# A change to a kernel

A Trainium2 kernel in Tile. Each change is traced through the code before it is run; then its result is given, and at the end why.

## The inputs

From the reference program:

~~~python
D_MODEL = 1024
BATCH = 1
SEQ = 2048
DEPTH = 1
GLA_HEADS = 4
GLA_WIDTH = 512
GLA_DV = GLA_WIDTH // GLA_HEADS
GLA_DK = GLA_DV // 2
GLA_KEY = GLA_HEADS * GLA_DK
GATE_RANK = 16
GATE_NORMALIZER = 16.0
GLA_CHUNK = 64
SG_GROUPS = 4
SG_WIDTH = 512
SG_CH = SG_WIDTH // SG_GROUPS
SG_CHUNK = 128
MIX_WIDTH = GLA_WIDTH + SG_WIDTH
D_FF = -(-8 * D_MODEL // (3 * 256)) * 256
NORM_EPS = 1e-5
W_Q = GLA_KEY
W_K = GLA_KEY
W_V = GLA_WIDTH
W_GLR = GATE_RANK
W_GOUT = GLA_WIDTH
W_SU = SG_WIDTH
W_SV = SG_WIDTH
IN_COLS = W_Q + W_K + W_V + W_GLR + W_GOUT + W_SU + W_SV
SPLITS = (W_Q,
          W_Q + W_K,
          W_Q + W_K + W_V,
          W_Q + W_K + W_V + W_GLR,
          W_Q + W_K + W_V + W_GLR + W_GOUT,
          W_Q + W_K + W_V + W_GLR + W_GOUT + W_SU)
kernel_name = "gla_sgu_parallel_hybrid_block"
_first_inputs = setup_inputs
_narrow_inputs = setup_inputs
~~~

The reference program's inputs, by name, type and shape:

~~~text
x: float32 [1, 2048, 1024]
norm1_w: float32 [1, 1024]
w_in: float32 [1, 1024, 2576]
w_gate_up: float32 [1, 16, 256]
b_gate_up: float32 [1, 256]
gla_norm_w: float32 [1, 128]
sg_ln_w: float32 [1, 4, 128]
sg_ln_b: float32 [1, 4, 128]
sg_w_s: float32 [1, 4, 128, 128]
sg_b_s: float32 [1, 4, 128]
w_out: float32 [1, 1024, 1024]
norm2_w: float32 [1, 1024]
w_ffn_gate: float32 [1, 1024, 2816]
w_ffn_up: float32 [1, 1024, 2816]
w_ffn_down: float32 [1, 2816, 1024]
final_norm_w: float32 [1024]
~~~

## The kernel

This version passes the check below. Parts that the changes do not touch are left out, as marked.

~~~python
from contextlib import ExitStack
import concourse.bass as bass
import concourse.tile as tile
from concourse import mybir
from concourse.masks import make_identity
from concourse._compat import with_exitstack
F32 = mybir.dt.float32
F32R = mybir.dt.float32r
I32 = mybir.dt.int32
BF16 = mybir.dt.bfloat16
AF = mybir.ActivationFunctionType
ALU = mybir.AluOpType
P = 128
D = 1024
T = 2048
NB = 512
TT = NB // P
KD = D // P
HEADS = 4
DK = 64
DV = 128
RANK = 16
CH = 64
DFF = 2816
NF = DFF // P
EPS = 1e-5
C_V, C_GLR, C_GOUT, C_SU, C_SV = 512, 1024, 1040, 1552, 2064
@with_exitstack
def hybrid_block(ctx, tc, x, norm1_w, w_in, w_gate_up, b_gate_up, gla_norm_w, sg_ln_w, sg_ln_b,
                 sg_w_s, sg_b_s, w_out, norm2_w, w_ffn_gate, w_ffn_up, w_ffn_down, final_norm_w, out):
    nc = tc.nc
    x2, o2 = x[0], out[0]
    w_in, w_out, w_g, w_u, w_d = w_in[0], w_out[0], w_ffn_gate[0], w_ffn_up[0], w_ffn_down[0]
    const = ctx.enter_context(tc.tile_pool(name="const", bufs=1))
    big = ctx.enter_context(tc.tile_pool(name="big", bufs=16))
    rawp = ctx.enter_context(tc.tile_pool(name="rawp", bufs=3))
    wp = ctx.enter_context(tc.tile_pool(name="wp", bufs=8))
    nwp = ctx.enter_context(tc.tile_pool(name="nwp", bufs=2))
    tp = ctx.enter_context(tc.tile_pool(name="tp", bufs=7))
    sm = ctx.enter_context(tc.tile_pool(name="sm", bufs=4))
    psp = ctx.enter_context(tc.tile_pool(name="psp", bufs=8, space=bass.MemoryType.PSUM))
    dram = ctx.enter_context(tc.tile_pool(name="dram", bufs=1, space=bass.MemoryType.DRAM))
    def ps():
        return psp.tile([P, 512], F32, name="ps", tag="ps")
    def bigt(dt, name):
        return big.tile([P, 4, 512], dt, name=name, tag="big")
    def tpt(name, dt=F32):
        return tp.tile([P, 512], dt, name=name, tag="tp")
    def f32(ap):
        return ap.bitcast(F32)
    bg = []
    def tick():
        for g in list(bg):
            if next(g, bg) is bg:
                bg.remove(g)
    def finish(g):
        while g in bg:
            if next(g, bg) is bg:
                bg.remove(g)
    def start(g):
        bg.append(g)
        return g
    half = const.tile([P, 4], F32, name="half")
    nc.vector.memset(half, -0.5)
    ident = const.tile([P, P], F32, name="ident")
    make_identity(nc, ident)
    def norm_w(w):
        t = nwp.tile([P, D], F32, name="nw", tag="nw")
        nc.sync.dma_start(t, w.partition_broadcast(P))
        return t
    def split(hi, lo, src):
        nc.scalar.copy(hi, src)
        nc.vector.tensor_tensor(lo, src, f32(hi), ALU.subtract)
    def view(pool, dt, name, a, b):
        t = pool.tile([P, 1024], dt, name=name, tag="slot")
        return t[:, :a * b].rearrange("p (a b) -> p a b", b=b)
    def load_w(srcs, a, b):
        raw = view(rawp, F32, "raw", a, b)
        o = 0
        for s in srcs:
            nc.sync.dma_start(raw[:, :, o:o + s.shape[2]], s)
            o += s.shape[2]
        hi, lo = view(wp, F32R, "whi", a, b), view(wp, F32R, "wlo", a, b)
        split(hi, lo, raw)
        return hi, lo
    def mm3(o, l, r, first, last):
        (lh, ll), (rh, rl) = l, r
        nc.tensor.matmul(o, lhsT=ll, rhs=rh, start=first, stop=False)
        nc.tensor.matmul(o, lhsT=lh, rhs=rl, start=False, stop=False)
        nc.tensor.matmul(o, lhsT=lh, rhs=rh, start=False, stop=last)
    def rsq(dst, ss, n, k):
        nc.vector.tensor_scalar(dst, ss, 1.0 / n, EPS, ALU.mult, ALU.add)
        nc.gpsimd.tensor_tensor(dst, dst, half[:, :k], ALU.pow)
    def row_rstd(src):
        junk = tp.tile([P, D], BF16, name="junk", tag="tp")
        st = sm.tile([P, 2], F32, name="st")
        nc.scalar.activation(junk, src, AF.Square, accum_out=st[:, 0:1])
        rsq(st[:, 1:2], st[:, 0:1], D, 1)
        return st[:, 1:2]
    class Act:
        def __init__(self, nk, name):
            self.nk = nk
            n = (nk + 3) // 4
            self.hi = [bigt(F32R, f"{name}h{i}") for i in range(n)]
            self.lo = [bigt(F32R, f"{name}l{i}") for i in range(n)]
        def __call__(self, k, a=0, b=NB):
            return self.hi[k // 4][:, k % 4, a:b], self.lo[k // 4][:, k % 4, a:b]
        def row(self, k, n=1):
            s = slice(k % 4, k % 4 + n)
            return self.hi[k // 4][:, s, :], self.lo[k // 4][:, s, :]
        def put(self, i, t, src):
            s = slice(t * P, (t + 1) * P)
            split(self.hi[i][:, :, s], self.lo[i][:, :, s], src.rearrange("p (a b) -> p a b", b=P))
    def row_tiles(u):
        return [u[t // 2].rearrange("p a b -> p (a b)")[:, (t % 2) * D:(t % 2 + 1) * D] for t in range(TT)]
    def norm_prep(src, w, xs=None):
        if xs is None:
            xs = rawp.tile([P, D], F32, name="xs", tag="slot")
        nc.vector.scalar_tensor_tensor(xs, src, row_rstd(src), w, ALU.mult, ALU.mult)
        return xs
    def norm_put(put, t, xs):
        for i in range(2):
            pt = ps()
            for k in range(4):
                nc.tensor.transpose(pt[:, k * P:(k + 1) * P], xs[:, (4 * i + k) * P:(4 * i + k + 1) * P], ident)
            put(i, t, pt)
    def dma_x(src, blk, ts=range(TT), hx=None):
        hx = hx or row_tiles([bigt(F32, f"hx{i}") for i in range(2)])
        for t in ts:
            r = blk * NB + t * P
            nc.sync.dma_start(hx[t], src[r:r + P, :])
        return hx
    def norm_rows(hx, put, w, xs=None):
        u = bigt(F32, "xsu").rearrange("p (c a) b -> p c (a b)", c=2)
        if xs is None:
            yield
            xs = norm_prep(hx[0], w, u[:, 0])
        for t in range(TT):
            nxt = norm_prep(hx[t + 1], w, u[:, (t + 1) % 2]) if t + 1 < TT else None
            yield
            norm_put(put, t, xs)
            xs = nxt
    def tok_load(w, col_list, k0, kk):
        return load_w([w[k0 * P:(k0 + kk) * P, c0:c0 + c].rearrange("(k p) c -> p k c", p=P) for c0, c in col_list], kk,
                      sum(c for _, c in col_list))
    def tok_group(w, col_list, act, ks=2, order=None, outer=False, done=None, before=None, ws=None, hook=None, pre=None):
        n = sum(c for _, c in col_list)
        order = order or list(range(0, act.nk, ks))
        acc = [None] * TT
        def load(k0):
            return tok_load(w, col_list, k0, min(ks, act.nk - k0))
        def products(t, k0, hi, lo):
            if acc[t] is None:
                acc[t] = ps()
            for j in range(hi.shape[1]):
                mm3(acc[t][:, :n], act(k0 + j, t * P, (t + 1) * P), (hi[:, j, :], lo[:, j, :]),
                    k0 == order[0] and j == 0, k0 == order[-1] and j == hi.shape[1] - 1)
        if outer:
            ws = ws or [load(k0) for k0 in order]
            for t in range(TT):
                for k0, (hi, lo) in zip(order, ws):
                    if hook:
                        hook(t, k0)
                    products(t, k0, hi, lo)
                done(t, acc[t])
                tick()
        else:
            for k0 in order:
                if before and k0 in before:
                    finish(before[k0])
                hi, lo = pre.pop(k0) if pre and k0 in pre else load(k0)
                for t in range(TT):
                    products(t, k0, hi, lo)
                    if k0 == order[-1]:
                        done(t, acc[t])
                tick()
    def col_load(w, c0):
        return [load_w([w[k0 * P:(k0 + 4) * P, c0:c0 + 2 * P].rearrange("(k p) c -> p k c", p=P)], 4, 2 * P) for k0 in (0, 4)]
    def col_pair(ws, act, a=0, b=NB):
        acc = [ps(), ps()]
        for i, (hi, lo) in enumerate(ws):
            for k in range(4):
                for c in range(2):
                    cs = slice(c * P, (c + 1) * P)
                    mm3(acc[c][:, :b - a], (hi[:, k, cs], lo[:, k, cs]), act(4 * i + k, a, b), i + k == 0, i == 1 and k == 3)
            tick()
        return acc
    hx = dma_x(x2, 0, [0])
    n1w = norm_w(norm1_w[0])
    xs0 = norm_prep(hx[0], n1w)
    first_cols = [(C_SV, 256), (C_GLR, RANK)]
    first_w = [tok_load(w_in, first_cols, k0, min(3, KD - k0)) for k0 in range(0, KD, 3)]
    dma_x(x2, 0, range(1, TT), hx)
    nT = Act(KD, "nT")
    g_n1 = norm_rows(hx, nT.put, n1w, xs0)
    next(g_n1)
    next(g_n1)
    start(g_n1)
    gnw = const.tile([P, DV], F32, name="gnw")
    nc.sync.dma_start(gnw, gla_norm_w[0].partition_broadcast(P))
    carry = const.tile([P, NB // CH, CH], F32, name="carry")
    nc.vector.memset(carry, 1.0)
    nc.vector.memset(carry[:, :, 0:1], 0.0)
    ones = tpt("ones")[:, :P]
    nc.vector.memset(ones, 1.0)
    keep = const.tile([P, P], F32, name="keep")
    nc.gpsimd.affine_select(keep, ones, [[1, P]], ALU.is_ge, 0.0, base=0, channel_multiplier=-1)
    nc.vector.memset(keep[0:CH, CH:P], 0.0)
    keep_i = keep.bitcast(I32)
    hd = dram.tile([T, D], F32, name="hd")
    ad = [dram.tile([7, NF // 2, P, NB], F32, name=f"ad{i}") for i in range(2)]
    td = dram.tile([4, NF // 2, P, 512], F32, name="td")
    bd = dram.tile([2, P, 4, NB], F32, name="bd")
    LR = 96
    wup = const.tile([LR, 2 * P], F32R, name="wup")
    glr = const.tile([P, TT, LR], F32, name="glr")
    nc.gpsimd.memset(glr, 0.0)
    wsT = const.tile([P, 4, P], F32, name="wsT")
    sgb = const.tile([P, 4, P], F32, name="sgb")
    cols = const.tile([P, 6], F32, name="cols")
    bgc, lnwc = cols[:, 0:2], cols[:, 2:6]
    def constants():
        wraw = tpt("wupraw")
        nc.gpsimd.memset(wraw[:LR, :2 * P], 0.0)
        for r in range(3):
            nc.sync.dma_start(wraw[32 * r:32 * r + RANK, :2 * P], w_gate_up[0])
        nc.scalar.copy(wup, wraw[:LR, :2 * P])
        nc.vector.tensor_tensor(wup[64:LR], wraw[64:LR, :2 * P], f32(wup[64:LR]), ALU.subtract)
        vecs = tpt("vecs")[:6, :P]
        nc.sync.dma_start(vecs[0:2], b_gate_up.rearrange("o (t p) -> (o t) p", p=P))
        nc.sync.dma_start(vecs[2:6], sg_ln_w[0])
        lnb_bc = tp.tile([P, 4, P], F32, name="lnb_bc", tag="tp")
        bs_bc = tp.tile([1, 4, P], F32, name="bs_bc", tag="tp")
        nc.sync.dma_start(lnb_bc, sg_ln_b[0].partition_broadcast(P))
        nc.sync.dma_start(bs_bc, sg_b_s[0].unsqueeze(0))
        raws = []
        for i in range(2):
            wraw = tpt("wraw").rearrange("p (a b) -> p a b", b=P)
            for j in range(2):
                nc.sync.dma_start(wraw[:, 2 * j], sg_w_s[0, 2 * i + j])
                nc.gpsimd.affine_select(wraw[:, 2 * j + 1], wraw[:, 2 * j], [[-1, P]], ALU.is_ge, 0.0, base=0, channel_multiplier=1)
                raws.append(wraw[:, 2 * j + 1])
        yield
        pv = ps()
        nc.tensor.transpose(pv[:, :6], vecs, ident[:6, :6])
        nc.vector.tensor_copy(cols, pv[:, :6])
        pw = ps()
        for g in range(4):
            nc.tensor.transpose(pw[:, g * P:(g + 1) * P], raws[g], ident)
        nc.vector.tensor_copy(wsT, pw.rearrange("p (a b) -> p a b", b=P))
        yield
        pb = ps()
        for g in range(4):
            o = pb[:, g * P:(g + 1) * P]
            nc.tensor.matmul(o, lhsT=lnb_bc[:, g, :], rhs=wsT[:, g, :], start=True, stop=False)
            nc.tensor.matmul(o, lhsT=ones[0:1, :], rhs=bs_bc[:, g, :], start=False, stop=True)
        nc.vector.tensor_copy(sgb, pb.rearrange("p (a b) -> p a b", b=P))
    def down_sums():
        for j in range(NF // 2):
            raw, t = bigt(F32, "wdraw"), bigt(F32, "wdt")
            for c in range(2):
                nc.sync.dma_start(raw[:, 2 * c:2 * c + 2].rearrange("p l d -> p (l d)"), w_d[(2 * j + c) * P:(2 * j + c + 1) * P, :])
            b11, b12, b21, b22 = (raw[:, i] for i in range(4))
            nc.vector.tensor_tensor(t[:, 0], b12, b11, ALU.subtract)
            nc.vector.tensor_tensor(t[:, 1], b22, t[:, 0], ALU.subtract)
            nc.vector.tensor_tensor(t[:, 2], b22, b12, ALU.subtract)
            nc.vector.tensor_tensor(t[:, 3], b21, t[:, 1], ALU.subtract)
            nc.sync.dma_start(td[:, j].rearrange("m p d -> p m d"), t)
            for _ in range(4):
                yield
    start(constants())
    start(down_sums())
    def mix(blk, nT, first_w, s0, s1):
        sv = bigt(F32, "sv")
        glrT = tp.tile([LR, NB], F32R, name="glrT", tag="tp")
        def first_done(t, acc):
            g = glr[:, t]
            hi = sm.tile([P, RANK], F32R, name="glrhi")
            nc.scalar.copy(hi, acc[:, 256:256 + RANK])
            nc.vector.tensor_copy(g[:, 0:RANK], f32(hi))
            nc.vector.tensor_copy(g[:, 64:64 + RANK], f32(hi))
            nc.vector.tensor_tensor(g[:, 32:32 + RANK], acc[:, 256:256 + RANK], f32(hi), ALU.subtract)
            nc.scalar.activation(sv[:, t, 0:256], acc[:, 0:256], AF.Gelu)
            start(glr_put(t, g))
        def glr_put(t, g):
            yield
            pg = ps()
            nc.tensor.transpose(pg[:LR, :P], g, ident)
            nc.vector.tensor_copy(glrT[:, t * P:(t + 1) * P], pg[:LR, :P])
        tok_group(w_in, first_cols, nT, ks=3, outer=blk == 0, done=first_done, ws=first_w)
        eu = bigt(F32, "eu")
        eu2 = bigt(F32, "eu2")
        eb, ei, ee = eu[:, 0:2], eu[:, 2:4], eu2[:, 0:2]
        kend = eu2[:, 2:4].rearrange("p a (c b) -> p (a c) b", b=2 * P).rearrange("p t (a b) -> p t a b", b=P)
        dec = sm.tile([P, 2, NB // CH], F32, name="dec", bufs=2)
        def decay():
            yield
            pks = [ps(), ps()]
            for p in range(2):
                nc.tensor.matmul(pks[p], lhsT=wup[:, p * P:(p + 1) * P], rhs=glrT, start=True, stop=True)
            for p in range(2):
                pk = pks[p]
# ... lines 303 to 307 left out
                nc.scalar.activation(ab, ab, AF.Ln, bias=1.0)
                nc.vector.tensor_tensor(la, la, ab, ALU.subtract)
                nc.vector.tensor_tensor_scan(bc, carry.rearrange("p c t -> p (c t)"), la, 0.0, ALU.mult, ALU.add)
                bc3 = bc.rearrange("p (c t) -> p c t", t=CH)
                nc.vector.tensor_tensor(la.rearrange("p (c t) -> p c t", t=CH), bc3[:, :, CH - 1:CH].to_broadcast([P, NB // CH, CH]), bc3, ALU.subtract)
                nc.scalar.activation(eb[:, p, :], bc, AF.Exp, scale=1.0 / 16.0)
                nc.scalar.activation(ei[:, p, :], bc, AF.Exp, scale=-1.0 / 16.0)
                nc.scalar.activation(ee[:, p, :], la, AF.Exp, scale=1.0 / 16.0)
                nc.vector.tensor_copy(dec[:, p, :], eb[:, p, :].rearrange("p (c t) -> p c t", t=CH)[:, :, CH - 1])
        g_dec = start(decay())
        ak = col_pair(col_load(w_in, 256), nT)
        finish(g_dec)
        for p in range(2):
            nc.vector.tensor_tensor(ei[:, p, :], ak[p], ei[:, p, :], ALU.mult)
            nc.vector.tensor_tensor(ee[:, p, :], ak[p], ee[:, p, :], ALU.mult)
        aq = col_pair(col_load(w_in, 0), nT)
        for p in range(2):
            nc.vector.scalar_tensor_tensor(eb[:, p, :], aq[p], DK ** -0.5, eb[:, p, :], ALU.mult, ALU.mult)
        qd, kinv = eb, ei
        v = bigt(F32, "v")
        def kend_put():
            yield
            for t in range(TT):
                pt = ps()
                for p in range(2):
                    nc.tensor.transpose(pt[:, p * P:(p + 1) * P], ee[:, p, t * P:(t + 1) * P], ident)
                nc.vector.tensor_copy(kend[:, t], pt[:, :2 * P].rearrange("p (a b) -> p a b", b=P))
                yield
        g_kend = start(kend_put())
        tok_group(w_in, [(C_V, 512)], nT, done=lambda t, acc: nc.scalar.copy(v[:, t, :], acc))
        finish(g_kend)
        stu = bigt(F32, "stu").rearrange("p a (b c) -> p (a b) c", c=2 * DV)
        states = [s0] + [stu[:, i].rearrange("p (a b) -> p a b", b=DV) for i in range(2 * TT - 1)] + [s1]
        scu = bigt(F32, "scu")
        scs = [scu[:, t].rearrange("p (h a b) -> p h a b", a=2, b=P) for t in range(TT)]
        nc.gpsimd.memset(scu, 0.0)
        def chunks():
            for t in range(TT):
                pu = [ps(), ps()]
                for c in range(2):
                    rows = slice(c * CH, (c + 1) * CH)
                    for h in range(HEADS):
                        p, hh = h // 2, h % 2
                        nc.tensor.matmul(pu[c][hh * DK:(hh + 1) * DK, p * DV:(p + 1) * DV],
                                         lhsT=kend[rows, t, p, hh * DK:(hh + 1) * DK],
                                         rhs=v[rows, t, h * DV:(h + 1) * DV], start=True, stop=True)
                for c in range(2):
                    state, new = states[2 * t + c:2 * t + c + 2]
                    for p in range(2):
                        nc.vector.scalar_tensor_tensor(new[:, p, :], state[:, p, :], dec[:, p, 2 * t + c:2 * t + c + 1],
                                                       pu[c][:, p * DV:(p + 1) * DV], ALU.mult, ALU.add)
                pq = [ps(), ps()]
                for p in range(2):
                    for hh in range(2):
                        nc.tensor.matmul(pq[hh][:, p * P:(p + 1) * P],
                                         lhsT=kinv[hh * DK:(hh + 1) * DK, p, t * P:(t + 1) * P],
                                         rhs=qd[hh * DK:(hh + 1) * DK, p, t * P:(t + 1) * P], start=True, stop=True)
                for hh in range(2):
                    nc.vector.copy_predicated(scs[t][:, hh], keep_i.unsqueeze(1).to_broadcast([P, 2, P]),
                                              pq[hh][:, :2 * P].rearrange("p (a b) -> p a b", b=P))
                yield
        g_chunks = start(chunks())
        tok_group(w_in, [(C_SV + 256, 256)], nT, ks=4,
                  done=lambda t, acc: nc.scalar.activation(sv[:, t, 256:512], acc[:, :256], AF.Gelu))
        def sv_norm():
            for t in range(TT):
                st = sm.tile([P, 4, 6], F32, name="bst")
                mv = sm.tile([P, 4, 2], F32, name="mv")
                rs = sm.tile([P, 4], F32, name="rs")
# ... lines 377 to 380 left out
                for g in range(4):
                    sl = sv[:, t, g * P:(g + 1) * P]
                    nc.vector.tensor_scalar(sl, sl, mv[:, g, 0:1], rs[:, g:g + 1], ALU.subtract, ALU.mult)
                yield
        g_svn = start(sv_norm())
        gw = bigt(F32, "gw")
        def gate_done(t, acc):
            nc.scalar.activation(gw[:, t, :], acc, AF.Silu)
            g3 = gw[:, t, :].rearrange("p (h e) -> p h e", e=DV)
            nc.vector.tensor_tensor(g3, g3, gnw.unsqueeze(1).to_broadcast([P, HEADS, DV]), ALU.mult)
        tok_group(w_in, [(C_GOUT, 512)], nT, done=gate_done)
        finish(g_chunks)
        finish(g_svn)
        mixT = Act(KD, "mixT")
        def attend():
            oms = []
            for t in range(TT + 2):
                if t >= 2:
                    pt = ps()
                    for h in range(HEADS):
                        nc.tensor.transpose(pt[:, h * P:(h + 1) * P], oms[t - 2][:, h * DV:(h + 1) * DV], ident)
                    mixT.put(0, t - 2, pt)
                if t >= TT:
                    yield
                    continue
                ss = sm.tile([P, HEADS], F32, name="ss")
                om, sq = tpt("om"), tpt("sq")
                oms.append(om)
                pos = [ps(), ps()]
                for p in range(2):
                    o = [pos[hh][:, p * DV:(p + 1) * DV] for hh in range(2)]
                    for hh in range(2):
                        h = 2 * p + hh
                        nc.tensor.matmul(o[hh], lhsT=scs[t][:, hh, p, :], rhs=v[:, t, h * DV:(h + 1) * DV], start=True, stop=False)
                    for c in range(2):
                        for hh in range(2):
                            nc.tensor.matmul(o[hh][c * CH:(c + 1) * CH],
                                             lhsT=qd[hh * DK:(hh + 1) * DK, p, t * P + c * CH:t * P + (c + 1) * CH],
                                             rhs=states[2 * t + c][hh * DK:(hh + 1) * DK, p, :], start=False, stop=True)
                for h in range(HEADS):
                    p, hh = h // 2, h % 2
                    nc.scalar.activation(sq[:, :DV], pos[hh][:, p * DV:(p + 1) * DV], AF.Square, accum_out=ss[:, h:h + 1])
                rsq(ss, ss, DV, HEADS)
                for h in range(HEADS):
                    p, hh = h // 2, h % 2
                    nc.vector.scalar_tensor_tensor(om[:, h * DV:(h + 1) * DV], pos[hh][:, p * DV:(p + 1) * DV], ss[:, h:h + 1],
                                                   gw[:, t, h * DV:(h + 1) * DV], ALU.mult, ALU.mult)
                yield
        g_att = start(attend())
        def gate_pair(i, acc):
            sus = []
            for c in range(2):
# ... lines 433 to 451 left out
        return mixT, g_att, pre
    def residual(hx, dh, acc, t):
        sl = hx[t][:, dh * 512:(dh + 1) * 512]
        nc.vector.tensor_tensor(sl, acc, sl, ALU.add)
    def project(blk, hx, mixT, g_att, pre, put, outer, ahead=None):
        def norm2_put(t, xs):
            yield
            if t == TT - 1:
                yield
            norm_put(put, t, xs)
        def out_done(t, acc):
            residual(hx, 1, acc, t)
            r = blk * NB + t * P
            nc.sync.dma_start(hd[r:r + P, :], hx[t])
            if outer:
                gens.append(start(norm2_put(t, norm_prep(hx[t], n2w))))
        def hook(t, k0):
            if t == TT - 1 and k0 == 0:
                ahead(2)
            if t == TT - 1 and k0 == KD - 2:
                finish(gens[t - 1])
        gens = []
        n2w = norm_w(norm2_w[0])
        tok_group(w_out, [(0, 512)], mixT, order=[4, 6, 0, 2], before={0: g_att}, pre=pre, done=lambda t, acc: residual(hx, 0, acc, t))
        tok_group(w_out, [(512, 512)], mixT, outer=outer, done=out_done, hook=hook)
        if not outer:
            start(norm_rows(hx, put, n2w))
        return gens
    ORDER = (1, 2, 5, 7, 6, 3, 4)
    AHEAD = 6
    class Weights:
        def __init__(self, w, c0, act, put, tmp, unit=False):
            srcs = [w[k0 * P:(k0 + 4) * P, c0:c0 + 2 * P].rearrange("(k p) c -> p k c", p=P) for k0 in (0, 4)]
            if unit:
                u = bigt(F32, "raw2").rearrange("p a (b c) -> p (a b) c", c=2 * P)
                raws = [u[:, 0:4], u[:, 4:8]]
            else:
                raws = [view(rawp, F32, "raw", 4, 2 * P) for _ in range(2)]
            for r, x in zip(raws, srcs):
                nc.sync.dma_start(r, x)
            self.a = {(c, j): raws[j][:, :, c * P:(c + 1) * P] for c in range(2) for j in range(2)}
            self.act, self.put, self.tmp, self.op, self.t = act, put, tmp, {}, {}
        def prep(self, m):
            a = self.a
            def comb(x, y, op, dst=None):
                dst = tpt("sw").rearrange("p (a b) -> p a b", b=P) if dst is None else dst
                nc.vector.tensor_tensor(dst, x, y, op)
                return dst
# ... lines 500 to 509 left out
            o = wp.tile([P, 2, 4, P], F32R, name="op", tag="slot")
            split(o[:, 0], o[:, 1], src)
            self.op[m] = o[:, 0], o[:, 1]
        def mul(self, m):
# ... lines 514 to 532 left out
            elif m == 4:
                nc.vector.tensor_tensor(t[7], t[7], o, ALU.add)
                self.put(1, 0, t[7], t[1], t[7])
    def gate_up(s, act):
        def matrices(i):
            unit = []
            def part(k):
                if not unit:
                    unit.append(bigt(F32, "cg"))
                return unit[0][:, k]
            def put_gate(c, l, x, y, tmp):
                g = part(2 * c + l)
                nc.vector.tensor_tensor(g, x, y, ALU.add)
                nc.scalar.activation(g, g, AF.Silu)
            def put_up(c, l, x, y, tmp):
                g = part(2 * c + l)
                u = tpt("u") if tmp is None else tmp
                nc.vector.tensor_tensor(u, x, y, ALU.add)
                nc.vector.tensor_tensor(g, u, g, ALU.mult)
                at = {(0, 0): 1, (1, 0): 2, (1, 1): 4}
                if (c, l) in at:
                    nc.sync.dma_start(ad[s][at[c, l] - 1, i], g)
                if (c, l) == (1, 0):
                    cs = bigt(F32, "cs")
                    a11, a21, a12, a22 = (part(k) for k in range(4))
                    nc.vector.tensor_tensor(cs[:, 0], a21, a22, ALU.add)
                    nc.vector.tensor_tensor(cs[:, 1], cs[:, 0], a11, ALU.subtract)
                    nc.vector.tensor_tensor(cs[:, 2], a11, a21, ALU.subtract)
                    nc.vector.tensor_tensor(cs[:, 3], a12, cs[:, 1], ALU.subtract)
                    nc.sync.dma_start(ad[s][4:7, i].rearrange("m p t -> p m t"), cs[:, 0:3])
                    nc.sync.dma_start(ad[s][2, i], cs[:, 3])
            def tmp_gate(m):
                return tpt("p1") if m == 1 else part({5: 1, 7: 2, 0: 3}[m])
            def tmp_up(m):
                return tpt(f"p{m}")
            return [lambda: Weights(w_g, 2 * i * P, act, put_gate, tmp_gate),
                    lambda: Weights(w_u, 2 * i * P, act, put_up, tmp_up, i == 0)]
        seq = []
        for i in range(NF // 2):
            mats = matrices(i)
            if i == 0:
                seq += [(2 * i + j, mats[j], m) for m in ORDER for j in range(2)]
            else:
                seq += [(2 * i + j, mats[j], m) for j in range(2) for m in ORDER]
        made, preps = {}, iter(seq)
        todo = [0]
        def ahead(n):
            while todo[0] < min(n, len(seq)):
                key, make, m = next(preps)
                if key not in made:
                    made[key] = make()
                made[key].prep(m)
                todo[0] += 1
        def run(late):
            for at, (key, _, m) in enumerate(seq):
                ahead(at + AHEAD + 1)
                if at == len(seq) - 5:
                    start(late)
                made[key].mul(m)
                tick()
        return ahead, run
    def down(s):
        wd = w_d.rearrange("(j c p) (l d) -> c l p j d", c=2, p=P, d=512)
        right = {1: wd[0, 0], 2: wd[1, 0], 3: wd[1, 1]}
        right.update({m: td[i].rearrange("j p d -> p j d") for i, m in enumerate((5, 6, 7, 4))})
        order = (1, 2, 6, 5, 7, 3, 4)
        grans = [(m, j, min(2, NF // 2 - j)) for m in order for j in range(0, NF // 2, 2)]
        loaded = []
        hx = []
        def unit_parts(name, k):
            a = bigt(F32R, name).rearrange("p (x a) b -> p x a b", x=2)
            return a[:, 0, :k], a[:, 1, :k]
        def load(spare=False):
            m, j, k = grans.pop(0)
            raw = view(rawp, F32, "raw", k, NB)
            nc.sync.dma_start(raw, ad[s][m - 1, j:j + k].rearrange("j p t -> p j t"))
            a = unit_parts("aop", k)
            split(*a, raw)
            if spare:
                raw = view(rawp, F32, "raw", k, NB)
                nc.sync.dma_start(raw, right[m][:, j:j + k])
                b = unit_parts("bop", k)
                split(*b, raw)
            else:
                b = load_w([right[m][:, j:j + k]], k, 512)
            loaded.append((a, b))
        def begin():
            load()
            yield
            load()
        def load_h():
            for i in range(2):
                us = [bigt(F32, f"hx{k}") for k in range(2)]
                hx.extend(row_tiles(us))
            for i in range(2):
                for t in range(TT):
                    dma_x(hd, 2 * s + i, [t], hx[i * TT:(i + 1) * TT])
                    yield
        def run(nxt):
# ... lines 632 to 634 left out
            def drain(m, t, o):
                h = {(i, l): hx[i * TT + t][:, l * 512:(l + 1) * 512] for i in range(2) for l in range(2)}
                ut = u[:, t]
                def add(i, l, y):
                    nc.vector.tensor_tensor(h[i, l], h[i, l], y, ALU.add)
                def finish_row(i, first):
                    st = sm.tile([P, 4], F32, name="st2")
                    for l in (first, 1 - first):
                        junk = tpt("junk", BF16)
                        nc.scalar.activation(junk, h[i, l], AF.Square, accum_out=st[:, l:l + 1])
                    nc.vector.tensor_tensor(st[:, 2:3], st[:, 0:1], st[:, 1:2], ALU.add)
                    rsq(st[:, 3:4], st[:, 2:3], D, 1)
                    r = (2 * s + i) * NB + t * P
                    for l in range(2):
                        cs = slice(l * 512, (l + 1) * 512)
                        nc.vector.scalar_tensor_tensor(h[i, l], h[i, l], st[:, 3:4], fw[:, cs], ALU.mult, ALU.mult)
                        nc.sync.dma_start(o2[r:r + P, cs], h[i, l])
                if m == 1:
                    nc.scalar.copy(ut, o)
                    add(0, 0, ut)
                elif m == 2:
                    add(0, 0, o)
                elif m == 6:
                    nc.vector.tensor_tensor(ut, ut, o, ALU.add)
                elif m == 5:
                    x = tpt("x")
                    nc.vector.tensor_tensor(x, ut, o, ALU.add)
                    add(0, 1, x)
                    add(1, 1, x)
                elif m == 7:
                    add(1, 1, o)
                    nc.vector.tensor_tensor(ut, ut, o, ALU.add)
                    add(1, 0, ut)
                elif m == 3:
                    add(0, 1, o)
                    finish_row(0, 0)
                elif m == 4:
                    add(1, 0, o)
                    finish_row(1, 1)
            def products(o, t, j, a, b, k):
                ts = slice(t * P, (t + 1) * P)
                mm3(o, (a[0][:, k, ts], a[1][:, k, ts]), (b[0][:, k], b[1][:, k]), j + k == 0, j + k == NF // 2 - 1)
            steps = range(0, NF // 2, 2)
            for m in order:
                if m == order[-1] and nxt is None:
                    while grans:
                        load(len(loaded) >= 4)
                    for t in range(TT):
                        o = ps()
                        for j, (a, b) in zip(steps, loaded):
                            for k in range(a[0].shape[1]):
                                products(o, t, j, a, b, k)
                        drain(m, t, o)
                    break
                acc = [ps() for _ in range(TT)]
                for j in steps:
                    while len(loaded) < 3 and grans:
                        load()
                    a, b = loaded.pop(0)
                    for k in range(a[0].shape[1]):
                        for t in range(TT):
                            products(acc[t], t, j, a, b, k)
                    tick()
                if m == order[-2] and nxt:
                    nxt()
                for t in range(TT):
                    drain(m, t, acc[t])
        return begin, run
    cs = [const.tile([P, 2, DV], F32, name=f"cs{i}") for i in range(2)]
    nc.vector.memset(cs[0], 0.0)
    for s in range(2):
        blk = 2 * s
        mixT, g_att, pre = mix(blk, nT, first_w, cs[0], cs[1])
        first_w = None
        hx1 = dma_x(x2, blk + 1)
        nT = Act(KD, "nT")
        g_n1 = start(norm_rows(hx1, nT.put, norm_w(norm1_w[0])))
        b1 = [None, None]
        def put_first(i, t, pt):
            if b1[i] is None:
                b1[i] = bigt(F32, f"b1{i}")
            nc.scalar.copy(b1[i][:, :, t * P:(t + 1) * P], pt.rearrange("p (a b) -> p a b", b=P))
            if t == TT - 1:
                nc.sync.dma_start(bd[i], b1[i])
        project(blk, hx, mixT, g_att, pre, put_first, False)
        finish(g_n1)
        blk += 1
        mixT, g_att, pre = mix(blk, nT, None, cs[1], cs[0])
        hx = hx1
        b1 = [bigt(F32, f"b1{i}") for i in range(2)]
        b2 = [None, None]
        tm = {}
        def operand(m, src):
            tm[m] = bigt(F32R, f"t{m}h"), bigt(F32R, f"t{m}l")
            split(*tm[m], src)
        def put_second(i, t, pt):
            ts = slice(t * P, (t + 1) * P)
            if b2[i] is None:
                b2[i] = bigt(F32, f"b2{i}")
            nc.scalar.copy(b2[i][:, :, ts], pt.rearrange("p (a b) -> p a b", b=P))
            if i == 0:
                if 5 not in tm:
                    tm[5] = bigt(F32R, "t5h"), bigt(F32R, "t5l")
                d = tpt("t5").rearrange("p (a b) -> p a b", b=P)
                nc.vector.tensor_tensor(d, b2[0][:, :, ts], b1[0][:, :, ts], ALU.subtract)
                split(tm[5][0][:, :, ts], tm[5][1][:, :, ts], d)
            else:
                b12, b22, b11, b21 = (b[:, :, ts] for b in b2 + b1)
                nc.vector.tensor_tensor(b12, b22, b12, ALU.subtract)
                nc.vector.tensor_tensor(b11, b12, b11, ALU.add)
                nc.vector.tensor_tensor(b21, b21, b11, ALU.subtract)
        def first_operands():
            for i in range(2):
                nc.sync.dma_start(b1[i], bd[i])
            yield
            operand(1, b1[0])
            yield
            operand(2, b1[1])
        start(first_operands())
        ahead, run = gate_up(s, tm)
        gens = project(blk, hx, mixT, g_att, pre, put_second, True, ahead)
        def last_operands():
            for g in gens:
                while g in bg:
                    yield
            for m, b in ((7, b2[0]), (6, b1[0]), (3, b2[1]), (4, b1[1])):
                operand(m, b)
                yield
        start(last_operands())
        d_start, d_run = down(s)
        run(d_start())
        tm.clear()
        nxt = {}
        def prefetch():
            nxt["hx"] = dma_x(x2, 2 * s + 2)
            nxt["nT"] = Act(KD, "nT")
            nxt["g"] = start(norm_rows(nxt["hx"], nxt["nT"].put, norm_w(norm1_w[0])))
        d_run(prefetch if s == 0 else None)
        if s == 0:
            finish(nxt["g"])
            hx, nT = nxt["hx"], nxt["nT"]
_INS = ['x', 'norm1_w', 'w_in', 'w_gate_up', 'b_gate_up', 'gla_norm_w', 'sg_ln_w', 'sg_ln_b', 'sg_w_s', 'sg_b_s',
        'w_out', 'norm2_w', 'w_ffn_gate', 'w_ffn_up', 'w_ffn_down', 'final_norm_w']
_OUTS = [((1, 2048, 1024), 'float32')]
def kernel(**inputs):
# ... lines 780 to 785 left out
    arrays, args = {}, []
    for name in _INS:
        a = _np.ascontiguousarray(inputs[name])
        arrays[f"in_{name}_dram"] = a
        args.append(nc.dram_tensor(f"in_{name}_dram", a.shape, _mybir.dt.from_np(a.dtype), kind="ExternalInput").ap())
    for i, (shape, dtype) in enumerate(_OUTS):
        dt = _mybir.dt.from_np(_np.dtype(dtype))
        args.append(nc.dram_tensor(f"out_{i}_dram", shape, dt, kind="ExternalOutput").ap())
# ... lines 794 to 799 left out
~~~

## The check

Each version is built for the chip and then run in the instruction-level simulator with its race detector on. The run must end, and the outputs must be finite and agree with the reference within bounds. A version can fail by a data race, a semaphore race, a deadlock, NaN or inf, wrong values, a read of memory that it has not written, or a refusal by the build. The simulator fills memory that was never written with NaN and refuses most reads of bytes that still belong to an earlier tile. Tile gives a tile its slot at its first write; tiles of one tag take their slots in the order in which the code first writes them, while other ready work may be reordered; a deadlock over slots is found when the kernel is built.

## Change 1, to the kernel above

~~~diff
--- before.py
+++ after.py
@@ -130,11 +130,11 @@
             r = blk * NB + t * P
             nc.sync.dma_start(hx[t], src[r:r + P, :])
         return hx
-    def norm_rows(hx, put, w, xs=None):
+    def norm_rows(hx, put, w, wait=1):
         u = bigt(F32, "xsu").rearrange("p (c a) b -> p c (a b)", c=2)
-        if xs is None:
-            yield
-            xs = norm_prep(hx[0], w, u[:, 0])
+        for _ in range(wait):
+            yield
+        xs = norm_prep(hx[0], w, u[:, 0])
         for t in range(TT):
             nxt = norm_prep(hx[t + 1], w, u[:, (t + 1) % 2]) if t + 1 < TT else None
             yield
@@ -143,7 +143,7 @@
     def tok_load(w, col_list, k0, kk):
         return load_w([w[k0 * P:(k0 + kk) * P, c0:c0 + c].rearrange("(k p) c -> p k c", p=P) for c0, c in col_list], kk,
                       sum(c for _, c in col_list))
-    def tok_group(w, col_list, act, ks=2, order=None, outer=False, done=None, before=None, ws=None, hook=None, pre=None):
+    def tok_group(w, col_list, act, ks=2, order=None, outer=None, done=None, before=None, ws=None, hook=None, pre=None):
         n = sum(c for _, c in col_list)
         order = order or list(range(0, act.nk, ks))
         acc = [None] * TT
@@ -157,12 +157,14 @@
                     k0 == order[0] and j == 0, k0 == order[-1] and j == hi.shape[1] - 1)
         if outer:
             ws = ws or [load(k0) for k0 in order]
-            for t in range(TT):
+            for ts in outer:
                 for k0, (hi, lo) in zip(order, ws):
                     if hook:
-                        hook(t, k0)
-                    products(t, k0, hi, lo)
-                done(t, acc[t])
+                        hook(ts[-1], k0)
+                    for t in ts:
+                        products(t, k0, hi, lo)
+                for t in ts:
+                    done(t, acc[t])
                 tick()
         else:
             for k0 in order:
@@ -187,13 +189,13 @@
         return acc
     hx = dma_x(x2, 0, [0])
     n1w = norm_w(norm1_w[0])
-    xs0 = norm_prep(hx[0], n1w)
+    dma_x(x2, 0, [1], hx)
     first_cols = [(C_SV, 256), (C_GLR, RANK)]
+    nT = Act(KD, "nT")
+    g_n1 = norm_rows(hx, nT.put, n1w, 0)
+    next(g_n1)
     first_w = [tok_load(w_in, first_cols, k0, min(3, KD - k0)) for k0 in range(0, KD, 3)]
-    dma_x(x2, 0, range(1, TT), hx)
-    nT = Act(KD, "nT")
-    g_n1 = norm_rows(hx, nT.put, n1w, xs0)
-    next(g_n1)
+    dma_x(x2, 0, range(2, TT), hx)
     next(g_n1)
     start(g_n1)
     gnw = const.tile([P, DV], F32, name="gnw")
@@ -203,9 +205,10 @@
     nc.vector.memset(carry[:, :, 0:1], 0.0)
     ones = tpt("ones")[:, :P]
     nc.vector.memset(ones, 1.0)
-    keep = const.tile([P, P], F32, name="keep")
-    nc.gpsimd.affine_select(keep, ones, [[1, P]], ALU.is_ge, 0.0, base=0, channel_multiplier=-1)
-    nc.vector.memset(keep[0:CH, CH:P], 0.0)
+    keep = const.tile([P, CH], F32, name="keep")
+    for c in range(2):
+        rows = slice(c * CH, (c + 1) * CH)
+        nc.gpsimd.affine_select(keep[rows], ones[rows, :CH], [[1, CH]], ALU.is_ge, 0.0, base=0, channel_multiplier=-1)
     keep_i = keep.bitcast(I32)
     hd = dram.tile([T, D], F32, name="hd")
     ad = [dram.tile([7, NF // 2, P, NB], F32, name=f"ad{i}") for i in range(2)]
@@ -256,6 +259,8 @@
             nc.tensor.matmul(o, lhsT=ones[0:1, :], rhs=bs_bc[:, g, :], start=False, stop=True)
         nc.vector.tensor_copy(sgb, pb.rearrange("p (a b) -> p a b", b=P))
     def down_sums():
+        for _ in range(8):
+            yield
         for j in range(NF // 2):
             raw, t = bigt(F32, "wdraw"), bigt(F32, "wdt")
             for c in range(2):
@@ -270,7 +275,7 @@
                 yield
     start(constants())
     start(down_sums())
-    def mix(blk, nT, first_w, s0, s1):
+    def mix(blk, nT, first_w):
         sv = bigt(F32, "sv")
         glrT = tp.tile([LR, NB], F32R, name="glrT", tag="tp")
         def first_done(t, acc):
@@ -287,7 +292,7 @@
             pg = ps()
             nc.tensor.transpose(pg[:LR, :P], g, ident)
             nc.vector.tensor_copy(glrT[:, t * P:(t + 1) * P], pg[:LR, :P])
-        tok_group(w_in, first_cols, nT, ks=3, outer=blk == 0, done=first_done, ws=first_w)
+        tok_group(w_in, first_cols, nT, ks=3, outer=((0,), (1,), (2,), (3,)) if blk == 0 else None, done=first_done, ws=first_w)
         eu = bigt(F32, "eu")
         eu2 = bigt(F32, "eu2")
         eb, ei, ee = eu[:, 0:2], eu[:, 2:4], eu2[:, 0:2]
@@ -320,10 +325,22 @@
         for p in range(2):
             nc.vector.tensor_tensor(ei[:, p, :], ak[p], ei[:, p, :], ALU.mult)
             nc.vector.tensor_tensor(ee[:, p, :], ak[p], ee[:, p, :], ALU.mult)
+        left = bigt(F32, "left").rearrange("p (a b) c -> p a b c", b=2)
+        rights = [bigt(F32, f"right{i}").rearrange("p t (a b d) -> p t b a d", b=2, d=DV) for i in range(2)]
+        def right(n):
+            return rights[n % 2][:, n // 2]
+        def mine(hh):
+            return slice(hh * DK, (hh + 1) * DK)
+        def other(hh):
+            return mine(1 - hh)
+        for hh in range(2):
+            nc.gpsimd.memset(left[other(hh), hh], 0.0)
         aq = col_pair(col_load(w_in, 0), nT)
         for p in range(2):
-            nc.vector.scalar_tensor_tensor(eb[:, p, :], aq[p], DK ** -0.5, eb[:, p, :], ALU.mult, ALU.mult)
-        qd, kinv = eb, ei
+            for hh in range(2):
+                rows = mine(hh)
+                nc.vector.scalar_tensor_tensor(left[rows, hh, p], aq[p][rows], DK ** -0.5, eb[rows, p, :], ALU.mult, ALU.mult)
+        kinv = ei
         v = bigt(F32, "v")
         def kend_put():
             yield
@@ -335,12 +352,11 @@
                 yield
         g_kend = start(kend_put())
         tok_group(w_in, [(C_V, 512)], nT, done=lambda t, acc: nc.scalar.copy(v[:, t, :], acc))
+        for c in range(2):
+            for hh in range(2):
+                src = v[c * CH:(c + 1) * CH].rearrange("q t (a b d) -> q (t a) b d", b=2, d=DV)[:, :, hh]
+                nc.sync.dma_start(rights[c][other(hh)].rearrange("q t b a d -> q (t a) b d")[:, :, hh], src)
         finish(g_kend)
-        stu = bigt(F32, "stu").rearrange("p a (b c) -> p (a b) c", c=2 * DV)
-        states = [s0] + [stu[:, i].rearrange("p (a b) -> p a b", b=DV) for i in range(2 * TT - 1)] + [s1]
-        scu = bigt(F32, "scu")
-        scs = [scu[:, t].rearrange("p (h a b) -> p h a b", a=2, b=P) for t in range(TT)]
-        nc.gpsimd.memset(scu, 0.0)
         def chunks():
             for t in range(TT):
                 pu = [ps(), ps()]
@@ -352,20 +368,28 @@
                                          lhsT=kend[rows, t, p, hh * DK:(hh + 1) * DK],
                                          rhs=v[rows, t, h * DV:(h + 1) * DV], start=True, stop=True)
                 for c in range(2):
-                    state, new = states[2 * t + c:2 * t + c + 2]
+                    n = 2 * t + c
                     for p in range(2):
-                        nc.vector.scalar_tensor_tensor(new[:, p, :], state[:, p, :], dec[:, p, 2 * t + c:2 * t + c + 1],
-                                                       pu[c][:, p * DV:(p + 1) * DV], ALU.mult, ALU.add)
+                        for hh in range(2):
+                            rows = mine(hh)
+                            new = right(n + 1)[rows, hh, p] if n + 1 < NB // CH else state[rows, p]
+                            nc.vector.scalar_tensor_tensor(new, right(n)[rows, hh, p], dec[rows, p, n:n + 1],
+                                                           pu[c][rows, p * DV:(p + 1) * DV], ALU.mult, ALU.add)
                 pq = [ps(), ps()]
                 for p in range(2):
-                    for hh in range(2):
-                        nc.tensor.matmul(pq[hh][:, p * P:(p + 1) * P],
-                                         lhsT=kinv[hh * DK:(hh + 1) * DK, p, t * P:(t + 1) * P],
-                                         rhs=qd[hh * DK:(hh + 1) * DK, p, t * P:(t + 1) * P], start=True, stop=True)
+                    for c in range(2):
+                        ts = slice((2 * t + c) * CH, (2 * t + c + 1) * CH)
+                        for hh in range(2):
+                            nc.tensor.matmul(pq[hh][other(hh), (2 * p + c) * CH:(2 * p + c + 1) * CH],
+                                             lhsT=kinv[mine(hh), p, ts], rhs=left[mine(hh), hh, p, ts], start=True, stop=True)
                 for hh in range(2):
-                    nc.vector.copy_predicated(scs[t][:, hh], keep_i.unsqueeze(1).to_broadcast([P, 2, P]),
-                                              pq[hh][:, :2 * P].rearrange("p (a b) -> p a b", b=P))
+                    rows = other(hh)
+                    nc.vector.copy_predicated(left[rows, hh, :, t * P:(t + 1) * P].rearrange("q p (c i) -> q p c i", i=CH),
+                                              keep_i[rows].unsqueeze(1).unsqueeze(1).to_broadcast([CH, 2, 2, CH]),
+                                              pq[hh][rows, :4 * CH].rearrange("q (p c i) -> q p c i", c=2, i=CH))
                 yield
+        for hh in range(2):
+            nc.scalar.copy(right(0)[mine(hh), hh], state[mine(hh)])
         g_chunks = start(chunks())
         tok_group(w_in, [(C_SV + 256, 256)], nT, ks=4,
                   done=lambda t, acc: nc.scalar.activation(sv[:, t, 256:512], acc[:, :256], AF.Gelu))
@@ -408,15 +432,11 @@
                 oms.append(om)
                 pos = [ps(), ps()]
                 for p in range(2):
-                    o = [pos[hh][:, p * DV:(p + 1) * DV] for hh in range(2)]
                     for hh in range(2):
-                        h = 2 * p + hh
-                        nc.tensor.matmul(o[hh], lhsT=scs[t][:, hh, p, :], rhs=v[:, t, h * DV:(h + 1) * DV], start=True, stop=False)
-                    for c in range(2):
-                        for hh in range(2):
-                            nc.tensor.matmul(o[hh][c * CH:(c + 1) * CH],
-                                             lhsT=qd[hh * DK:(hh + 1) * DK, p, t * P + c * CH:t * P + (c + 1) * CH],
-                                             rhs=states[2 * t + c][hh * DK:(hh + 1) * DK, p, :], start=False, stop=True)
+                        for c in range(2):
+                            n = 2 * t + c
+                            nc.tensor.matmul(pos[hh][c * CH:(c + 1) * CH, p * DV:(p + 1) * DV],
+                                             lhsT=left[:, hh, p, n * CH:(n + 1) * CH], rhs=right(n)[:, hh, p], start=True, stop=True)
                 for h in range(HEADS):
                     p, hh = h // 2, h % 2
                     nc.scalar.activation(sq[:, :DV], pos[hh][:, p * DV:(p + 1) * DV], AF.Square, accum_out=ss[:, h:h + 1])
@@ -472,7 +492,7 @@
                 finish(gens[t - 1])
         gens = []
         n2w = norm_w(norm2_w[0])
-        tok_group(w_out, [(0, 512)], mixT, order=[4, 6, 0, 2], before={0: g_att}, pre=pre, done=lambda t, acc: residual(hx, 0, acc, t))
+        tok_group(w_out, [(0, 512)], mixT, order=[4, 0, 6, 2], before={0: g_att}, pre=pre, done=lambda t, acc: residual(hx, 0, acc, t))
         tok_group(w_out, [(512, 512)], mixT, outer=outer, done=out_done, hook=hook)
         if not outer:
             start(norm_rows(hx, put, n2w))
@@ -677,38 +697,42 @@
             steps = range(0, NF // 2, 2)
             for m in order:
                 if m == order[-1] and nxt is None:
-                    while grans:
-                        load(len(loaded) >= 4)
-                    for t in range(TT):
-                        o = ps()
+                    for ts in ((0, 1), (2,), (3,)):
+                        acc = {t: ps() for t in ts}
                         for j, (a, b) in zip(steps, loaded):
                             for k in range(a[0].shape[1]):
-                                products(o, t, j, a, b, k)
-                        drain(m, t, o)
+                                for t in ts:
+                                    products(acc[t], t, j, a, b, k)
+                        for t in ts:
+                            drain(m, t, acc[t])
                     break
                 acc = [ps() for _ in range(TT)]
                 for j in steps:
-                    while len(loaded) < 3 and grans:
-                        load()
+                    while len(loaded) < (5 if m == order[-2] and nxt is None else 3) and grans:
+                        load(len(loaded) >= 3)
                     a, b = loaded.pop(0)
                     for k in range(a[0].shape[1]):
                         for t in range(TT):
                             products(acc[t], t, j, a, b, k)
                     tick()
-                if m == order[-2] and nxt:
-                    nxt()
+                if m == order[-2]:
+                    if nxt:
+                        nxt()
+                    else:
+                        while grans:
+                            load(len(loaded) >= 4)
                 for t in range(TT):
                     drain(m, t, acc[t])
         return begin, run
-    cs = [const.tile([P, 2, DV], F32, name=f"cs{i}") for i in range(2)]
-    nc.vector.memset(cs[0], 0.0)
+    state = const.tile([P, 2, DV], F32, name="state")
+    nc.vector.memset(state, 0.0)
     for s in range(2):
         blk = 2 * s
-        mixT, g_att, pre = mix(blk, nT, first_w, cs[0], cs[1])
+        mixT, g_att, pre = mix(blk, nT, first_w)
         first_w = None
         hx1 = dma_x(x2, blk + 1)
         nT = Act(KD, "nT")
-        g_n1 = start(norm_rows(hx1, nT.put, norm_w(norm1_w[0])))
+        g_n1 = start(norm_rows(hx1, nT.put, norm_w(norm1_w[0]), 2))
         b1 = [None, None]
         def put_first(i, t, pt):
             if b1[i] is None:
@@ -716,17 +740,18 @@
             nc.scalar.copy(b1[i][:, :, t * P:(t + 1) * P], pt.rearrange("p (a b) -> p a b", b=P))
             if t == TT - 1:
                 nc.sync.dma_start(bd[i], b1[i])
-        project(blk, hx, mixT, g_att, pre, put_first, False)
+        project(blk, hx, mixT, g_att, pre, put_first, None)
         finish(g_n1)
         blk += 1
-        mixT, g_att, pre = mix(blk, nT, None, cs[1], cs[0])
+        mixT, g_att, pre = mix(blk, nT, None)
         hx = hx1
         b1 = [bigt(F32, f"b1{i}") for i in range(2)]
         b2 = [None, None]
         tm = {}
         def operand(m, src):
             tm[m] = bigt(F32R, f"t{m}h"), bigt(F32R, f"t{m}l")
-            split(*tm[m], src)
+            for k in range(4):
+                split(tm[m][0][:, k], tm[m][1][:, k], src[:, k])
         def put_second(i, t, pt):
             ts = slice(t * P, (t + 1) * P)
             if b2[i] is None:
@@ -738,26 +763,29 @@
                 d = tpt("t5").rearrange("p (a b) -> p a b", b=P)
                 nc.vector.tensor_tensor(d, b2[0][:, :, ts], b1[0][:, :, ts], ALU.subtract)
                 split(tm[5][0][:, :, ts], tm[5][1][:, :, ts], d)
-            else:
-                b12, b22, b11, b21 = (b[:, :, ts] for b in b2 + b1)
-                nc.vector.tensor_tensor(b12, b22, b12, ALU.subtract)
-                nc.vector.tensor_tensor(b11, b12, b11, ALU.add)
-                nc.vector.tensor_tensor(b21, b21, b11, ALU.subtract)
+        def sums():
+            b12, b22, b11, b21 = b2 + b1
+            return (b12, b22, b12, ALU.subtract), (b11, b12, b11, ALU.add), (b21, b21, b11, ALU.subtract)
         def first_operands():
             for i in range(2):
                 nc.sync.dma_start(b1[i], bd[i])
             yield
+            yield
             operand(1, b1[0])
             yield
             operand(2, b1[1])
         start(first_operands())
         ahead, run = gate_up(s, tm)
-        gens = project(blk, hx, mixT, g_att, pre, put_second, True, ahead)
+        gens = project(blk, hx, mixT, g_att, pre, put_second, ((0, 1), (2,), (3,)), ahead)
         def last_operands():
             for g in gens:
                 while g in bg:
                     yield
-            for m, b in ((7, b2[0]), (6, b1[0]), (3, b2[1]), (4, b1[1])):
+            s7, s6, s4 = sums()
+            for m, b, args in ((7, b2[0], s7), (6, b1[0], s6), (3, b2[1], None), (4, b1[1], s4)):
+                if args:
+                    for k in range(4):
+                        nc.vector.tensor_tensor(*(b[:, k] for b in args[:3]), args[3])
                 operand(m, b)
                 yield
         start(last_operands())
~~~

### Trace

1. Hunks in order.
   - `norm_rows` takes `wait`; the first `xs` moves from `rawp` to `xsu` (tag big).
   - `tok_group`'s `outer` becomes groups of t, with up to two accumulators at once.
   - The prologue is reordered.
   - `keep` shrinks to [128,64], written by two selects.
   - `down_sums` starts eight ticks later.
   - `mix`: `left`, `rights[0..1]` replace `stu`, `scu`; four SBUF-to-SBUF DMAs copy `v`; scores land in `left`; one K=128 matmul replaces two.
   - `project` order is [4,0,6,2].
   - `down` loads further ahead with spare big slots.
   - `cs` becomes `state`; the row-block sums move into `last_operands`.

2. Prologue. With `wait` 0, the first `next` prepares rows 0 and 1, both already loaded by `dma_x(..., [0])` and `[1]`. The second `next` puts 0 and prepares 2; `dma_x(x2, 0, range(2, TT), hx)` precedes it. Every source is written before it is read.

3. `keep`. `affine_select(keep[rows], ones[rows, :CH], [[1, CH]], ... channel_multiplier=-1)` needs i >= j within each half. For rows 64..127 this holds if the channel counts from the operand's first partition. The Trainium skill does not say for this instruction. If it counted absolutely, the lower half would be all zero and the values wrong. This stays a residual risk; the two halves with `base=0` fit the relative reading.

4. Layout of `left`: [128, hh, p, 512]. Rows `mine(hh)` take q from `aq[p][rows]`; rows `other(hh)` are zeroed by `nc.gpsimd.memset(left[other(hh), hh], 0.0)`. hh=0: q in 0..63, scores in 64..127; hh=1 is swapped. Every byte has a writer.

5. Layout of `rights`: columns (a b d), so a=p, b=hh, at (2p+hh)*128, which is head h's column in `v`. The DMA merges (t a): strides 512 and 256 with a of 2, so eight blocks of stride 256 on both sides. Chunk n=2t+c reads v rows c*64.. into `rights[c]`, slot t, partitions `other(hh)`. n=0: rights[0], t=0. n=5: rights[1], t=2. n=7: rights[1], t=3. The remaining rows `mine(hh)` come from `nc.scalar.copy(right(0)[mine(hh), hh], state[mine(hh)])` for n=0, and from chunk n-1 for n=1..7. All are filled before `attend`, which follows `finish(g_chunks)`.

6. Recurrence. n=0 writes `right(1)` from `right(0)`, `dec[...,0]` and `pu[0]`; n=7 writes `state[rows, p]`. Does that overwrite the initial value too early? The copy out of `state` precedes it in code, and Tile tracks that WAR. The next block starts from the same tile, initially set by `memset(state, 0.0)`.

7. Scores. Output `pq[hh][other(hh), (2p+c)*64...]`, K=64 from `mine(hh)`, M=64. Could two row tiles write one bank? pq[0] is written only from rows 0..63 and pq[1] only from rows 64..127, in separate banks, so the PSUM page's row-tile warning is not met. Each matmul is its own start/stop group in disjoint columns, so clearing bits loses no partial sum.

8. `copy_predicated`: output [64,2,2,64], mask [64,1,1,64] broadcast, data column (2p+c)*64+i. The output, the mask and the PSUM data all start at `other(hh)`, so the quadrants match. Three free dims suffice, and element sizes are 4 bytes. Masked places keep the memset zero.

9. `attend`: lhsT `left[:, hh, p, n*64:]` (128x64), rhs `right(n)[:, hh, p]` (128x128). The rows `mine` give q·state; the rows `other` give scores·v, key j meeting key j. This equals the two removed products. Output rows c*64 of `pos[hh]` are all covered. No K-half tiles share a bank.

10. Big slots in `mix`, bufs 16. Before mixT: hx 2, nT 4, sv, left, two rights, gw = 11, since v, eu, eu2 end with `chunks`; with mixT 15. The old count was 12 and 16. `down_sums` steps shift by 8, a multiple of its four-tick period. By the printed ticks, with four assumed for `gate_pair` (its lines are left out), its last two passes fall in block 1 around ticks 45 and 49: live 13+2 and 11+2. In block 1's opening, the second norm's b1, xsu and old hx overlap: after the last `norm_prep`, old hx is free, leaving hx1 2, nT 4, xsu, b1 2, sv, eu, eu2, left = 13, plus 2. No circular wait appears.

11. `project`: order [4,0,6,2] calls `finish(g_att)` before k0=0, so mixT's first half is written. Start is on `order[0]`, stop on 2. For groups ((0,1),(2,),(3,)), the three `xs` tiles for t=0,1,2 fill `rawp`'s three slots; the tick after group 2 puts 0 and 1, freeing two for the weights `raw`. `gens[2]` exists at the hook for t=3.

12. `last_operands`. s7: b12=b22-b12; s6: b11=b12+b11; s4: b21=b21-b11; each precedes its operand and follows every put. operand(1) and operand(2) run in project ticks 3 and 4, before any sum changes b1. b1[0] now lives to s4. At operand(3): tm 12, b1[0], b1[1], b2[1], raw2, cg = 17 in code order. Does it lock? raw2 is freed by the last `prep`, which uses the wp and tp tags, needs only operators freed by products m=1,2,5, and does not need tm[3]. That work may run ahead, leaving 16. Lines of `prep` and `mul` are left out, so this rests on printed dependencies. The tm[7] key is set at run tick 2, before mul(7) at index 6.

13. `down`, last half. In m=3: non-spare loads give way, and at the end four loaded pairs are all spare. Then `load(len(loaded) >= 4)` adds two: aop 6 + bop 6 = 12, hx 4, total 16. `u`'s allocation is left out; its last use is in m=7's drain, before m=3, so it can be free. The fit is exact. `zip(steps, loaded)` sees six pairs, from j=0 to j=10. PSUM: four draining plus two new banks, within eight.

14. Weighing. The riskiest new access is the K=128 read of `right(n)` and `left`, closed by the state copy, the `right(n + 1)` writes and the DMAs, with the zero memset. Left open are the channel origin in `affine_select` and the tight big slots in steps 12 and 13, for which a deadlock would come first, at build. No printed line leads to a failure; a pass is forecast.

Verdict before the run: it passes the check (chance of passing: 82 in 100).

### Result

The version passed the check.

## Why change 1 passed

A near version read memory that it had not written, or went out of bounds:

~~~text
RuntimeError: Attempt to read data for sbuf tensor hx1_89 (id: 9) accessed memory that's uninitialized
~~~

From that version to this one:

~~~diff
--- before.py
+++ after.py
@@ -131,7 +131,7 @@
             nc.sync.dma_start(hx[t], src[r:r + P, :])
         return hx
-    def norm_rows(hx, put, w, first=False):
+    def norm_rows(hx, put, w, wait=1):
         u = bigt(F32, "xsu").rearrange("p (c a) b -> p c (a b)", c=2)
-        if not first:
+        for _ in range(wait):
             yield
         xs = norm_prep(hx[0], w, u[:, 0])
@@ -193,9 +193,9 @@
     first_cols = [(C_SV, 256), (C_GLR, RANK)]
     nT = Act(KD, "nT")
-    g_n1 = norm_rows(hx, nT.put, n1w, True)
-    next(g_n1)
+    g_n1 = norm_rows(hx, nT.put, n1w, 0)
     next(g_n1)
     first_w = [tok_load(w_in, first_cols, k0, min(3, KD - k0)) for k0 in range(0, KD, 3)]
     dma_x(x2, 0, range(2, TT), hx)
+    next(g_n1)
     start(g_n1)
     gnw = const.tile([P, DV], F32, name="gnw")
@@ -493,5 +493,5 @@
         gens = []
         n2w = norm_w(norm2_w[0])
-        tok_group(w_out, [(0, 512)], mixT, order=[4, 6, 0, 2], before={0: g_att}, pre=pre, done=lambda t, acc: residual(hx, 0, acc, t))
+        tok_group(w_out, [(0, 512)], mixT, order=[4, 0, 6, 2], before={0: g_att}, pre=pre, done=lambda t, acc: residual(hx, 0, acc, t))
         tok_group(w_out, [(512, 512)], mixT, outer=outer, done=out_done, hook=hook)
         if not outer:
@@ -733,5 +733,5 @@
         hx1 = dma_x(x2, blk + 1)
         nT = Act(KD, "nT")
-        g_n1 = start(norm_rows(hx1, nT.put, norm_w(norm1_w[0])))
+        g_n1 = start(norm_rows(hx1, nT.put, norm_w(norm1_w[0]), 2))
         b1 = [None, None]
         def put_first(i, t, pt):
~~~

The place that could break most easily is the hand-advanced `norm_rows` in the prologue. Started with `wait` 0, it runs `norm_prep` for rows 0 and 1 on its first `next(g_n1)`. On its second it puts row 0 and at once calls `norm_prep(hx[2], ...)`.

`row_tiles` puts rows 2 and 3 in the second tile, named `hx1`. That tile is first written by `dma_x(x2, 0, range(2, TT), hx)`.

Here only one `next(g_n1)` precedes that line and the second follows it, so the load comes before the read in code order. The near version called `next(g_n1)` twice before the line. Row 2 was therefore traced as read with no earlier write, and the message is an uninitialized read of `hx1_89`. The message gives no row, but in this prologue `hx[2]` is the only row of that tile read before the load.

The deciding rule is in the code and the message: dependencies follow the order in which instructions are traced, and a later load cannot order an earlier read.

The rest holds too. Every row of `left` and `rights` has a writer: the memset, the q product, the predicated copy, the four DMAs, the state copy and the recurrence. The pass shows nothing about a chip.

The trace in hindsight. The forecast was right. Step 2 decided it: it placed the second `next` after the load of rows 2 and 3, exactly the ordering the near version lacked. Recounted: 11 and 15 against 12 and 16 big slots in step 10, 17 tiles in step 12, and four spare pairs plus two, 12 + 4 = 16 slots, in step 13 all hold.

The pass settles, for the simulator, the doubt in step 3 about the channel origin of `affine_select`, and shows the build found no slot deadlock in steps 10, 12 and 13. Step 10 assumed four ticks for `gate_pair`; step 12 rested on unprinted parts of `prep` and `mul`, and step 13 on the unprinted allocation of `u`.

To carry over. When a change moves a `next()` on a generator that prepares one row ahead, count which row each advance reads and check that its load is already issued above that call.
